# A change to a kernel

A Trainium2 kernel in raw Bass. Each change is traced through the code before it is run; then its result is given, and at the end why.

## The inputs

From the reference program:

~~~python
D_MODEL = 1024
BATCH = 1
SEQ = 512
DEPTH = 1
CHUNK = 64
N_MEM = 256
EPS = 1e-6
ROPE_THETA = 10000.0
NEG = -1e30
A_HEADS = 4
A_DK = 64
A_DV = 2 * A_DK
A_QK_W = A_HEADS * 2 * A_DK
A_WIDTH = A_HEADS * A_DV
Q_BLOCK = 128
B_HEADS = 8
B_DH = 64
B_WIDTH = B_HEADS * B_DH
B_LEFT_CHUNKS = 8
B_MAX_REL = 256
X_HEADS = 4
X_DH = D_MODEL // X_HEADS
D_FF = -(-(8 * D_MODEL) // (3 * 256)) * 256
OFF_QA = 0
OFF_KA = OFF_QA + A_QK_W
OFF_VA = OFF_KA + A_QK_W
OFF_QB = OFF_VA + A_WIDTH
OFF_KB = OFF_QB + B_WIDTH
OFF_VB = OFF_KB + B_WIDTH
OFF_GA = OFF_VB + B_WIDTH
OFF_GB = OFF_GA + D_MODEL
IN_COLS = OFF_GB + D_MODEL
GRID_W = 64
CTX_LEN = 256
D_HYENA = 512
D_GLA = D_MODEL - D_HYENA
GLA_HEADS = 4
GLA_DK = D_GLA // 2
GLA_DV = D_GLA
GLA_HEAD_DK = GLA_DK // GLA_HEADS
GLA_HEAD_DV = GLA_DV // GLA_HEADS
GATE_RANK = 16
GATE_NORMALIZER = 16.0
GLA_CHUNK = 64
SHORT_CONV = 3
FILTER_EMB = 33
FILTER_BANDS = (FILTER_EMB - 1) // 2
FILTER_HIDDEN = 64
FAST_DECAY_PCT = 0.3
def setup_inputs(seed=0):
    out = dict(first_inputs(seed))
    for name, value in second_inputs(seed + 1).items():
        if name != "x":
            out[name + "_2"] = value
    return out
def setup_inputs(seed=0):
    import zlib
    import numpy as np
    out = dict(_drawn_inputs(seed))
    spreads = {}
    factors = {'lam_k1': 3.595,
     'lam_q2': 3.807,
     'rel_bias': 8.0,
     'norm_cross_g': 8.0,
     'norm_mem_g': 6.595,
     'ctx_2': 3.68,
     'c_ctx_2': 4.791,
     'conv_b_2': 3.777,
     'gk_b_fwd_2': 8.0,
     'gk_w_bwd_2': 3.787,
     'gk_b_bwd_2': 8.0,
     'gla_norm_2': 8.0,
     'norm_ffn_g': 5.65,
     'norm_mlp_2': 3.799}
    for name, (base, spread) in spreads.items():
        noise = np.random.default_rng([zlib.crc32(name.encode()), seed]).standard_normal(out[name].shape)
        drawn = base * np.exp(spread * noise) if base else spread * noise
        out[name] = __import__('jax').numpy.asarray(drawn.astype(out[name].dtype))
    for name, factor in factors.items():
        out[name] = (out[name] * factor).astype(out[name].dtype)
    return out
~~~

## The kernel

This version passes the check below. Parts that the changes do not touch are left out, as marked.

~~~python
from contextlib import ExitStack
import concourse.bass as bass
import numpy as np
from concourse import mybir
ALU = mybir.AluOpType
ACT = mybir.ActivationFunctionType
AX = mybir.AxisListType
F32 = mybir.dt.float32
F32R = mybir.dt.float32r
P = 128
D = 1024
DT = D // P
S = 512
ST = S // P
MEM = 256
EPS = 1e-6
# ... lines 17 to 19 left out
A_HEADS, A_DK = 4, 64
B_HEADS, B_DH = 8, 64
X_HEADS = 4
# ... lines 23 to 26 left out
MAX_REL = 256
REL = 2 * MAX_REL + 1
# ... lines 29 to 40 left out
SLOTS = 3
SLAB_KT = 8
VEC_ROWS = [("norm_mix_g", 8), ("norm_cross_g", 8), ("norm_mem_g", 8), ("norm_ffn_g", 8),
# ... lines 44 to 47 left out
VEC_AT, _at = {}, 0
for _name, _n in VEC_ROWS:
    VEC_AT[_name] = _at
    _at += _n
VECS = _at
VEC_SPLIT = VEC_AT["b_ada_2"]
class Stage:
    def __init__(self, name, n, kt, source, unroll=3):
        self.name, self.n, self.kt, self.source, self.unroll, self.base = name, n, kt, source, unroll, 0
class Pos:
    def __init__(self, stage, it, j, lo):
        self.it, self.j, self.lo = it, j, lo
        self.pair = it * (stage.unroll // 2) + (lo + j) // 2
        self.i = it * stage.unroll + (lo + j)
        b = stage.base + lo + j
        self.slot = b % SLOTS
        self.turn = it * (stage.unroll // SLOTS) + b // SLOTS
        self.u = self.i + stage.base
def each_unit(eng, stage, body, lo=0, hi=None):
    hi = stage.n if hi is None else hi
    k = stage.unroll
    start = lo
    if stage.base + lo < SLOTS:
        for j in range(k):
            body(Pos(stage, 0, j, lo))
        start = lo + k
    n = (hi - start) // k
    if n >= 2:
        with eng.Fori(0, n, 1) as it:
            for j in range(k):
                body(Pos(stage, it, j, start))
        start += n * k
    for j in range(hi - start):
        body(Pos(stage, j // k, j % k, start))
class Own:
    def __init__(self, eng, sem):
        self.eng, self.sem, self.n, self.at = eng, sem, 0, 0
# ... lines 85 to 89 left out
    def step(self, ins):
        self.mark(ins)
        self.settle()
# ... lines 93 to 96 left out
def build(nc, t, out):
    ctx = ExitStack()
    with ctx:
        top = [16512]
        def place(name, shape, dt=F32, at=None):
# ... lines 102 to 107 left out
        def sem(name):
            return ctx.enter_context(nc.semaphore(name))
# ... lines 110 to 114 left out
        hH = place("hH", [P, DT, S], F32R)
        hL = place("hL", [P, DT, S], F32R)
        r_at = top[0]
        r = place("r", [P, S])
        acc = place("acc", [P, S])
        tmp = [place(f"tmp{i}", [P, S]) for i in range(4)]
        ident = place("ident", [P, P])
        ones = place("ones", [P, P])
        swap = place("swap", [P, P])
        anti = place("anti", [P, P])
        vec = place("vec", [P, VECS])
# ... lines 126 to 129 left out
        lam_parts = place("lam_parts", [P, 4, A_DK])
# ... lines 131 to 136 left out
        def z(name, kb, shape, dt=F32):
            return place(name, shape, dt, at=Z + int(kb * 1024))
        def hz(name, kb, shape, dt=F32):
            return place(name, shape, dt, at=h_at + int(kb * 1024))
        qA = z("qA", 0, [P, 4, S])
        kA = z("kA", 8, [P, 4, S])
        qB = z("qB", 16, [P, 4, S])
# ... lines 144 to 148 left out
        rope = z("rope", 64, [P, 2, S])
        vecload = z("vecload", 68, [P, 2, P])
        bias_t = z("bias_t", 80, [P, B_HEADS, S])
# ... lines 152 to 154 left out
        rel_ext = z("rel_ext", 16, [B_HEADS, 768])
# ... lines 156 to 166 left out
        rm = z("rm", 88, [P, MEM])
        kc = z("kc", 48, [P, DT, MEM])
        vc = z("vc", 56, [P, 2, D])
        qc = z("qc", 64, [P, DT, S])
        oH = z("oH", 0, [P, DT, S], F32R)
        oL = z("oL", 16, [P, DT, S], F32R)
# ... lines 173 to 176 left out
        ctxtok = z("ctxtok", 88, [P, 2, D])
        ctxT = z("ctxT", 96, [P, DT, MEM])
        rc = z("rc", 88, [P, MEM])
# ... lines 180 to 237 left out
        ps = ctx.enter_context(nc.psum_tensor("ps", [P, 8, S], F32))
        def bank(i, n=S, m=P):
            return ps[0:m, i, 0:n]
# ... lines 241 to 294 left out
        for s_ in stages:
            s_.base = total
            total += s_.n
        st = {s_.name: s_ for s_ in stages}
# ... lines 299 to 303 left out
        unit_done = sem("unit_done")
        bank_free = sem("bank_free")
        res = {n: sem("res_" + n) for n in
               ("rope", "up", "out", "co", "gu", "dn2", "wo", "m1", "m2_3")}
        tok_in, const_in, vec_in, lam_in, rope_in, rel_in = (
            sem(n) for n in ("tok_in", "const_in", "vec_in", "lam_in", "rope_in", "rel_in"))
        vec_t, vec_ok, x_t, x_sq, x_c, x_acc, stat_sum, stat_v, stat_r = (
            sem(n) for n in ("vec_t", "vec_ok", "x_t", "x_sq", "x_c", "x_acc", "stat_sum",
                             "stat_v", "stat_r"))
        silu_c, rel_ok, rel_out, rel_back, rel_mm, bias_ok = (
            sem(n) for n in ("silu_c", "rel_ok", "rel_out", "rel_back", "rel_mm", "bias_ok"))
        rot_done, roped, v_turned, v_kept, sig_done = (
            sem(n) for n in ("rot_done", "roped", "v_turned", "v_kept", "sig_done"))
        cond_ok, mod_in, mod_mm, lam_exp, lam_ok = (
            sem(n) for n in ("cond_ok", "mod_in", "mod_mm", "lam_exp", "lam_ok"))
        row_out = [sem(f"row_out{i}") for i in range(4)]
        scored, maxed, exped, normed, turned, kept, pv_done, pv_out = (
            {k: sem(f"{k}_{n}") for k in "abc"} for n in
            ("scored", "maxed", "exped", "normed", "turned", "kept", "pv_done", "pv_out"))
        head_sq, head_mm, head_v, head_r = (sem(n) for n in ("head_sq", "head_mm", "head_v", "head_r"))
# ... lines 324 to 330 stand in the diff
        kend_mm, kend_kept, state_mm, state_ok, fb_mm, att_ok, o_mm, o_sq = (
            sem(n) for n in ("kend_mm", "kend_kept", "state_mm", "state_ok", "fb_mm", "att_ok", "o_mm", "o_sq"))
        gh_mm, gh_v, gh_r, gh_y = (sem("gla_head_" + n) for n in ("mm", "v", "r", "y"))
        f_mm, f_arg, f_sin, f_out = (sem("filt_" + n) for n in ("mm", "arg", "sin", "out"))
        ab_done, ab_sq, ab_h, ab_l, nrm_mm, nrm_v, nrm_r = (
            sem(n) for n in ("ab_done", "ab_sq", "ab_h", "ab_l", "nrm_mm", "nrm_v", "nrm_r"))
        w_ok, wt_mm, wt_h, wt_l, y_t, y_h, y_l, yt_mm, y2_ok = (
            sem(n) for n in ("w_ok", "wt_mm", "wt_h", "wt_l", "y_t", "y_h", "y_l", "yt_mm", "y2_ok"))
        fin_h, fin_t, fin_c, fin_out = (sem(n) for n in ("fin_h", "fin_t", "fin_c", "fin_out"))
        STATS = ["x", "mem", "cross", "ctx", "ffn", "fin1", "mix2", "mlp2", "fin2"]
        stat_no = {n: i for i, n in enumerate(STATS)}
        def wide(a):
            return a[:].rearrange("p (a b) c -> p a (b c)", a=2)
        def vcol(name, i=0):
            c = VEC_AT[name]
            if isinstance(i, int):
                return vec[:, c + i:c + i + 1]
            return vec[:, c:c + 8][:, bass.ds(i, 1)]
        ATT = {"a": (A_HEADS * ST, 2, 3), "b": (B_HEADS * ST, 3, 4), "c": (X_HEADS * ST, 3, 4)}
        def keys_of(kind, qt):
            return 2 if kind == "c" else qt + 1
        block = ctx.enter_context(nc.Block())
        CONSTS_IN = 16 * 2 + 5
        @block.sync
        def _(sp):
            sp.dma_start(ident[:], t["k_square"][0]).then_inc(tok_in, 16)
# ... lines 357 to 362 stand in the diff
                        sp.wait_ge(low_done, pos.u - (SLOTS - 1))
                    dst = wide(raw[pos.slot]) if stage.name == "ada" else raw[pos.slot][:, 0:stage.kt, 0:width(stage)]
                    sp.dma_start(dst, stage.source(pos)).then_inc(slab_in[pos.slot], 16)
                each_unit(sp, stage, load, lo, hi)
            for name in ("rope", "va", "qkb", "vb", "gate"):
                stream(st[name])
            sp.wait_ge(const_in, CONSTS_IN)
            for d, name in enumerate(("gk_w_fwd_2", "gk_w_bwd_2")):
                sp.dma_start(gate_w[d * RANK:(d + 1) * RANK, d, :], t[name][0]).then_inc(gate_in, 16)
            stream(st["ada"])
            stream(st["up"], 0, 3)
            sp.wait_ge(pv_out["b"], B_HEADS // 2)
# ... lines 375 to 407 left out
        def _(pool):
# ... lines 409 to 416 left out
            pool.dma_start(hankel[:], bass.AP(bias_dram, MAX_REL - P + 1, [[1, P], [768, B_HEADS], [1, S]])).then_inc(rel_back, 16)
            def low(stage):
                n = width(stage)
                def one(pos):
                    pool.wait_ge(high_done, pos.u + 1)
                    pool.tensor_tensor(WL[pos.slot][:, 0:stage.kt, 0:n], raw[pos.slot][:, 0:stage.kt, 0:n],
                                       WH[pos.slot][:, 0:stage.kt, 0:n].bitcast(F32),
                                       ALU.subtract).then_inc(low_done, 1)
                each_unit(pool, stage, one)
            for stage in stages:
                low(stage)
# ... lines 428 to 444 stand in the diff
                    act.wait_ge(result or unit_done, value)
                n = width(s_)
                act.activation(WH[slot][:, 0:s_.kt, 0:n], raw[slot][:, 0:s_.kt, 0:n],
                               ACT.Copy).then_inc(high_done, 1)
            def follow(stage, after=None, result=None, lo=0):
                def inner(pos):
                    high(stage, pos.slot, pos.turn + 1, result, pos.u + 1)
                    if after:
                        after(pos)
                inside = max(lo, stage.n - SLOTS)
                if inside > lo and stage.n > SLOTS:
                    each_unit(act, stage, inner, lo, inside)
                for i in range(max(inside, lo), stage.n):
                    pos = Pos(stage, i // stage.unroll, i % stage.unroll, 0)
                    high_at(stage.base + i + SLOTS, result)
                    if after:
                        after(pos)
            def high_at(u, result=None):
                if u < len(all_units):
                    high(all_units[u][0], u % SLOTS, u // SLOTS, result, u - SLOTS + 1)
            def prep_tile(n, n0, k, dst, squares):
                act.wait_ge(x_t, n0 + k + 1)
                if k >= 2:
                    act.wait_ge(x_acc, n0 + k - 1)
                act.activation(dst, bank(3 + k % 2, n), ACT.Copy).then_inc(x_c, 1)
                act.wait_ge(x_c, n0 + k + 1)
                act.activation(squares[k % 2][:, 0:n], dst, ACT.Square).then_inc(x_sq, 1)
            def prep(tiles, n0, keep):
                for k in range(DT):
                    prep_tile(tiles * P, n0, k, keep[:, k, :], tmp[2:4])
            def stat(name, dst, n=S):
                act.wait_ge(stat_v, stat_no[name] + 1)
                act.activation(dst[:, 0:n], tmp[3][:, 0:n], ACT.Sqrt).then_inc(stat_r, 1)
            def finish(stat_name):
                stat(stat_name, r)
                for k in range(DT):
                    act.wait_ge(fin_t, k + 1)
                    act.activation(final[:, :, k * P:(k + 1) * P],
                                   bank(3 + k % 2).rearrange("p (t c) -> p t c", c=P), ACT.Copy).then_inc(fin_c, 1)
# ... lines 484 to 498 stand in the diff
                    act.wait_ge(v_turned, n0 + i + 1)
                    act.activation(dst[:, 0:tt, i * P:(i + 1) * P],
                                   bank(5 + (n0 + i) % 2, tt * P).rearrange("p (t c) -> p t c", c=P),
                                   ACT.Copy).then_inc(v_kept, 1)
                return one
            def values(stage, dst, n0, tt=ST):
# ... lines 505 to 525 left out
            def attend(kind):
                items, lag, ahead = ATT[kind]
                comps = 2 if kind == "a" else 1
                for s_ in range(items + lag):
                    if s_ < items:
# ... lines 531 to 533 left out
                        for c in range(comps):
                            j = 2 * (n % 2) + c
                            if kind == "a":
                                src, dst = bank(3 + j, nk), pA[n % 2][:, c, 0:nk]
                                if n >= 2:
                                    act.wait_ge(turned["a"], n - 1)
                                scale = A_DK ** -0.5
                            elif kind == "b":
                                src, dst, scale = pB[n % 4][:, 0:nk], pB[n % 4][:, 0:nk], 1.0
                            else:
                                src, dst, scale = bank(3 + n % 4, nk), pC[n % 4][:, 0:nk], 1.0 / 16
# ... lines 545 to 553 left out
                    if m >= 0:
                        h, qt = m // ST, m % ST
                        kn = keys_of(kind, qt)
                        act.wait_ge(turned[kind], m + 1)
                        if h >= 2:
                            act.wait_ge(pv_done[kind], h - 1)
                        dst = (pcT if kind == "c" else attT)[h % 2]
# ... lines 561 to 588 stand in the diff
                if (pos.lo + pos.j) % 2 == 0:
                    act.wait_ge(bank_free, pos.u + 1)
                    act.activation(tmp[pos.slot][:], tmp[pos.slot][:], ACT.Silu).then_inc(silu_done, 1)
            follow(st["gu"], silu)
            for name in ("dn0", "dn1", "dn2"):
                follow(st[name])
            act.wait_ge(stat_v, stat_no["fin1"] + 1)
            act.activation(r[:], tmp[2][:], ACT.Sqrt).then_inc(stat_r, 1)
# ... lines 597 to 701 left out
        def _(pe):
            def prep_tile(src, tiles, n0, k):
                if k >= 2:
                    pe.wait_ge(x_c, n0 + k - 1)
                for i in range(tiles):
                    ins = pe.transpose(ps[:, 3 + k % 2, i * P:(i + 1) * P], src[:, i, k * P:(k + 1) * P], ident[:])
                ins.then_inc(x_t, 1)
            def prep(src, tiles, n0):
                for k in range(DT):
                    prep_tile(src, tiles, n0, k)
            def stat(name, ready, value, n=S):
                pe.wait_ge(ready, value)
                pe.matmul(bank(7, n), ones[:], acc[:, 0:n], start=True, stop=True).then_inc(stat_sum, 1)
            def unit(pos, stage, rh, rl, n=S, m=P, extra=None):
                pe.wait_ge(low_done, pos.u + 1)
                if not isinstance(pos.u, int) or pos.u >= SLOTS:
                    pe.wait_ge(bank_free, pos.u - (SLOTS - 1))
                for dst, rh_, rl_, n_ in [(bank(pos.slot, n, m), rh, rl, n)] + ([extra(pos)] if extra else []):
                    k = 0
                    for w, a in ((WH, rh_), (WH, rl_), (WL, rh_)):
                        for q in range(stage.kt):
                            ins = pe.matmul(dst, w[pos.slot][:, q, 0:m], a[:, q, :], start=(k == 0),
                                            stop=(k == 3 * stage.kt - 1))
                            k += 1
                ins.then_inc(unit_done, 1)
            def opening(name, rh, rl, order, ready, group):
                stage = st[name]
                first = [Pos(stage, 0, j, 0) for j in range(group)]
                pe.wait_ge(low_done, stage.base + group)
                if stage.base:
                    pe.wait_ge(bank_free, stage.base - SLOTS + group)
                for c, (value, q) in enumerate(order):
                    if value:
                        pe.wait_ge(ready, value)
                    for pos in first:
                        for e, (w, a) in enumerate(((WH, rh), (WH, rl), (WL, rh))):
                            ins = pe.matmul(bank(pos.slot), w[pos.slot][:, q, :], a[:, q, :],
                                            start=(c == 0 and e == 0), stop=(c == stage.kt - 1 and e == 2))
                        if c == stage.kt - 1:
                            ins.then_inc(unit_done, 1)
            def after_opening(name, rh, rl, order, ready, group=1):
                opening(name, rh, rl, order, ready, group)
                units(name, rh, rl, S, group)
            def tiles(n0=0, n=DT):
                return [(n0 + k + 1, k) for k in range(n)]
            def units(name, rh, rl, n=S, lo=0, hi=None):
                stage = st[name]
                each_unit(pe, stage, lambda pos: unit(pos, stage, rh, rl, n), lo, hi)
            def finish(stat_name):
                for k in range(DT):
# ... lines 752 to 754 left out
                    for i in range(ST):
                        ins = pe.transpose(ps[:, 3 + k % 2, i * P:(i + 1) * P], tmp[k % 2][:, i * P:(i + 1) * P], ident[:])
                    ins.then_inc(fin_t, 1)
            pe.wait_ge(tok_in, 32)
# ... lines 759 to 770 stand in the diff
                for b in range(ST):
                    d = ST - 1 - b
                    ins = pe.matmul(ps[:, 5 + h % 2, b * P:(b + 1) * P], hankel[:, h, d * P:(d + 1) * P],
                                    anti[:], start=(b == 0), stop=True, skip_group_check=True)
                ins.then_inc(rel_mm, 1)
            stage = st["rope"]
            for i in range(stage.n + 1):
                if i == 0:
                    opening("rope", hH, hL, tiles(), h_ok, 2)
# ... lines 780 to 805 left out
            def ada(i):
                u = st["ada"].base + i
                pe.wait_ge(low_done, u + 1)
                if i % 4 == 0 and i:
                    pe.wait_ge(bank_free, u)
                for q in range(2):
                    for w in (WH, WL):
                        k = 2 * (i % 4) + q
                        ins = pe.matmul(bank(1, S, 4), cR[:, k, :], wide(w[u % SLOTS])[:, q, :],
                                        start=(k == 0 and w is WH), stop=(k == DT - 1 and w is WL))
# ... lines 816 to 822 stand in the diff
                        q = slice(qt * P, (qt + 1) * P)
                        if kind == "a":
                            if n >= 2:
# ... lines 826 to 832 left out
                        elif kind == "b":
# ... lines 834 to 836 left out
                            ins = pe.matmul(bank(3 + n % 4, nk), qB[rows, h // 2, q], kB[rows, h // 2, 0:nk],
                                            start=True, stop=True)
                        else:
                            if n >= 4:
                                pe.wait_ge(exped["c"], n - 3)
                            for j in range(2):
# ... lines 843 to 849 stand in the diff
                        pe.wait_ge(normed[kind], m + 1)
                        if m >= 2:
                            pe.wait_ge(kept[kind], m - 1)
                        src = {"a": lambda c: pA[m % 2][:, 0, c], "b": lambda c: pB[m % 4][:, c],
                               "c": lambda c: pC[m % 4][:, c]}[kind]
# ... lines 855 to 861 stand in the diff
                            if h >= 1:
                                pe.wait_ge(pv_out["c"], 2 * h)
                            for j in range(2):
# ... lines 865 to 867 left out
                        else:
                            if kind == "a":
                                if h >= 1:
                                    pe.wait_ge(pv_out["a"], h)
                                v, c, rows = vA, slice(h * P, (h + 1) * P), slice(0, P)
                            else:
                                if h >= 2 and h % 2 == 0:
                                    pe.wait_ge(pv_out["b"], h // 2)
                                v, c, rows = vB, slice(h * B_DH, (h + 1) * B_DH), slice(64 * (h % 2), 64 * (h % 2) + 64)
                            for b in range(ST):
# ... lines 878 to 883 stand in the diff
            pe.wait_ge(bias_ok, B_HEADS + 1)
            pe.wait_ge(cond_ok, 1)
# ... lines 886 to 899 stand in the diff
            pe.wait_ge(mod_in, 16)
            for c in range(4):
                ins = pe.transpose(ps[:, 5, c * 48:(c + 1) * 48], mod_rows[:, c, :], ident[0:48, 0:48])
            ins.then_inc(mod_mm, 1)
            opening("out", mgH, mgL, tiles(), res["up"], 1)
            pe.wait_ge(x_acc, 2 * DT)
            pe.matmul(bank(6, MEM), ones[:], mem_acc[:], start=True, stop=True).then_inc(stat_sum, 1)
            units("out", mgH, mgL, S, 1)
            units("mk", memH, memL, MEM, 0, 3)
# ... lines 909 to 922 stand in the diff
            pe.wait_ge(res["gu"], 15)
            units("dn0", fH[:, 0:8], fL[:, 0:8])
            units("dn1", fH[:, 8:15], fL[:, 8:15])
            pe.wait_ge(res["gu"], FT)
            units("dn2", fH[:, 15:22], fL[:, 15:22])
            stat("fin1", res["dn2"], DT)
            pe.matmul(bank(6), ones[:], acc2[:], start=True, stop=True).then_inc(stat_sum, 1)
# ... lines 930 to 1048 left out
            for c in range(HT):
                for tt in range(HT):
                    for j in range(2):
                        src = (tmp[tt][:] if j == 0 else decay[:, tt, :])[:, c * P:(c + 1) * P]
# ... lines 1053 to 1084 left out
        def _(dve):
# ... lines 1086 to 1088 left out
            def stat(name, n=S, at=7):
                dve.wait_ge(stat_sum, stat_no[name] + 1)
                own.step(dve.tensor_scalar(tmp[3][:, 0:n], bank(at, n), 1.0 / D, EPS, ALU.mult, ALU.add))
                dve.reciprocal(tmp[3][:, 0:n], tmp[3][:, 0:n]).then_inc(stat_v, 1)
            def split(src, dh, dl):
                own.step(dve.tensor_scalar(dh, src, 1.0, None, ALU.mult))
                return dve.tensor_tensor(dl, src, dh.bitcast(F32), ALU.subtract)
            def prep(tiles, n0):
                n = tiles * P
                own.step(dve.memset(acc[:], 0.0))
                for k in range(DT):
                    dve.wait_ge(x_sq, n0 + k + 1)
                    dve.tensor_tensor(acc[:, 0:n], acc[:, 0:n], tmp[2 + k % 2][:, 0:n], ALU.add).then_inc(x_acc, 1)
                    dve.wait_ge(x_acc, n0 + k + 1)
            def finish(stat_name, g):
                stat(stat_name)
                dve.wait_ge(stat_r, stat_no[stat_name] + 1)
                for k in range(DT):
                    if k >= 2:
                        dve.wait_ge(fin_t, k - 1)
                    dve.scalar_tensor_tensor(tmp[k % 2][:], x[:, k, :], vcol(g, k), r[:], ALU.mult, ALU.mult).then_inc(fin_h, 1)
            dve.wait_ge(rel_in, 16)
            dve.tensor_copy(rel_ext[:, REL:768], rel_ext[:, REL - 1:REL].to_broadcast([B_HEADS, 768 - REL])).then_inc(rel_ok, 1)
# ... lines 1112 to 1119 stand in the diff
                if k >= 2:
                    dve.wait_ge(h_ok, k - 1)
                own.step(dve.tensor_scalar(tmp[k % 2][:], x[:, k, :], vcol("norm_mix_g", k), None, ALU.mult))
                split(tmp[k % 2][:], hH[:, k, :], hL[:, k, :]).then_inc(h_ok, 1)
            dve.wait_ge(h_ok, DT)
            dve.wait_ge(lam_in, 64)
            for c in range(2):
                own.step(dve.tensor_tensor(lam_parts[:, 2 * c, :], lam_parts[:, 2 * c, :], lam_parts[:, 2 * c + 1, :], ALU.mult))
                dve.reduce_sum(lam_s[:, c:c + 1], lam_parts[:, 2 * c, :], AX.X).then_inc(lam_ok, 1)
# ... lines 1129 to 1149 left out
            def times_r(stage, dst, rr=r, n=S, buffers=None):
                def one(pos):
                    dve.wait_ge(unit_done, pos.u + 1)
                    if buffers:
                        buffers(pos)
                    dve.tensor_tensor(dst(pos), bank(pos.slot, n), rr[:, 0:n], ALU.mult).then_inc(bank_free, 1)
                return one
# ... lines 1157 to 1169 left out
            for half, dst in ((0, qB), (4, kB)):
                for i in range(4):
                    u = st["qkb"].base + half + i
                    dve.wait_ge(unit_done, u + 1)
                    dve.tensor_tensor(dst[:, i, :], bank(u % SLOTS), r[:], ALU.mult).then_inc(bank_free, 1)
            values("vb", 4)
            stage = st["gate"]
            def gate_buffer(pos):
                if not isinstance(pos.i, int) or pos.i >= SLOTS:
                    dve.wait_ge(sig_done, pos.i - (SLOTS - 1))
            each_unit(dve, stage, times_r(stage, lambda pos: tmp[pos.slot][:], buffers=gate_buffer), 0, 3)
# ... lines 1181 to 1187 stand in the diff
                        k = 2 * (n % 4)
                        dve.wait_ge(scored[kind], n + 1)
                        if kind == "a":
                            own.step(dve.tensor_reduce(tiny[:, k:k + 2], ps[:, 3 + 2 * (n % 2):5 + 2 * (n % 2), 0:nk], AX.X, ALU.max))
                            dve.tensor_scalar(tiny[:, k:k + 2], tiny[:, k:k + 2], -(A_DK ** -0.5), None, ALU.mult).then_inc(maxed[kind], 1)
                        elif kind == "b":
                            if n >= 4:
                                dve.wait_ge(turned["b"], n - 3)
                            own.step(dve.tensor_tensor_reduce(
                                out=pB[n % 4][:, 0:nk], in0=bank(3 + n % 4, nk), in1=bias_t[:, h, S - nk:S],
                                scale=float(B_DH) ** -0.5, scalar=-3.0e38, op0=ALU.add, op1=ALU.max,
# ... lines 1199 to 1204 left out
                    if 0 <= n < items:
# ... lines 1206 to 1208 left out
                        if kind == "a":
                            own.step(dve.reciprocal(tiny[:, 8 + k:10 + k], tiny[:, 8 + k:10 + k]))
                            own.step(dve.tensor_scalar(pA[n % 2][:, 1, 0:nk], pA[n % 2][:, 1, 0:nk], tiny[:, 9 + k:10 + k],
                                                       lam_s[:, 7:8], ALU.mult, ALU.mult))
                            dve.scalar_tensor_tensor(pA[n % 2][:, 0, 0:nk], pA[n % 2][:, 0, 0:nk], tiny[:, 8 + k:9 + k],
                                                     pA[n % 2][:, 1, 0:nk], ALU.mult, ALU.add).then_inc(normed[kind], 1)
                        else:
# ... lines 1216 to 1223 stand in the diff
                            dve.tensor_copy(qA[:, h, :], bank(0)).then_inc(pv_out["a"], 1)
                        elif kind == "b" and h % 2 == 1:
                            dve.wait_ge(pv_done["b"], h + 1)
                            dve.tensor_copy(qB[:, h // 2, :], bank(0)).then_inc(pv_out["b"], 1)
                        elif kind == "c":
                            dve.wait_ge(pv_done["c"], h + 1)
                            for j in range(2):
                                own.step(dve.tensor_copy(tmp[j][:], bank(j)))
                                own.step(dve.tensor_scalar(oH[:, 2 * h + j, :], tmp[j][:], 1.0, None, ALU.mult))
# ... lines 1233 to 1256 stand in the diff
                own.mark(dve.tensor_scalar(m, m, vcol("norm_mem_g", k), None, ALU.mult))
                own.settle()
                own.step(split(m, memH[:, k, :], memL[:, k, :]))
                dve.tensor_tensor(mem_acc[:], mem_acc[:], mem_sq[k % 2][:], ALU.add).then_inc(x_acc, 1)
                dve.wait_ge(x_acc, 8 + k + 1)
            own.step(dve.memset(mem_acc[:], 0.0))
            for k in range(DT):
                for half in range(2):
                    u = st["up"].base + 2 * k + half
                    dve.wait_ge(unit_done, u + 1)
                    dve.tensor_tensor(tmp[2 * half][:], bank(u % SLOTS), gates[:, half * DT + k, :], ALU.mult).then_inc(bank_free, 1)
# ... lines 1268 to 1274 left out
            def residual(stage, scale=None, g=None, squares=True, done=None, second=None):
                per = (4 if g else 4 if second else 1) if squares else 0
                if squares:
                    own.step(dve.memset(acc[:], 0.0))
                n0 = own.n
                def one(pos):
                    own.group(n0, pos.i, per)
                    xm = x[:, bass.ds(pos.i, 1), :][:, 0]
                    dve.wait_ge(unit_done, pos.u + 1)
                    if scale is None:
                        dve.tensor_tensor(xm, bank(pos.slot), xm, ALU.add).then_inc(bank_free, 1)
                    else:
                        dve.scalar_tensor_tensor(xm, bank(pos.slot), scale(pos.i), xm, ALU.mult, ALU.add).then_inc(bank_free, 1)
                    taken(pos.u)
                    if not squares:
                        return
                    own.mark(dve.tensor_tensor(tmp[0][:], xm, xm, ALU.mult))
                    if second:
                        own.step(dve.tensor_scalar(tmp[1][:], xm, vcol(second, pos.i), None, ALU.mult))
                        own.step(dve.tensor_tensor(tmp[1][:], tmp[1][:], tmp[1][:], ALU.mult))
                        own.mark(dve.tensor_tensor(acc2[:], acc2[:], tmp[1][:], ALU.add))
                    if g is None:
                        own.settle()
                        dve.tensor_tensor(acc[:], acc[:], tmp[0][:], ALU.add).then_inc(res[done], 1)
                        dve.wait_ge(res[done], pos.i + 1)
                        return
                    own.step(dve.tensor_scalar(tmp[1][:], xm, vcol(g, pos.i), None, ALU.mult))
                    own.mark(dve.tensor_tensor(acc[:], acc[:], tmp[0][:], ALU.add))
                    h_, l_ = (y_[:, bass.ds(pos.i, 1), :][:, 0] for y_ in (hH, hL))
                    split(tmp[1][:], h_, l_).then_inc(res[done], 1)
                    dve.wait_ge(res[done], pos.i + 1)
                each_unit(dve, stage, one)
                own.leave(n0 + per * stage.n)
            dve.wait_ge(mod_mm, 1)
            for c in range(2):
                own.step(dve.tensor_tensor(mod[:, :, c], ps[:, 5, c * 48:(c + 1) * 48],
                                           vec[:, VEC_AT["b_ada_2"]:VEC_AT["b_ada_2"] + 48], ALU.add))
                ins = dve.tensor_tensor(mod[:, :, c], ps[:, 5, (2 + c) * 48:(3 + c) * 48], mod[:, :, c], ALU.add)
# ... lines 1313 to 1321 stand in the diff
            stat("cross")
            each_unit(dve, stage, one, 3)
# ... lines 1324 to 1340 stand in the diff
            n0 = own.n
            def swiglu(pos):
                dve.wait_ge(unit_done, pos.u + 1)
                if (pos.lo + pos.j) % 2 == 0:
                    dve.tensor_tensor(tmp[pos.slot][:], bank(pos.slot), r[:], ALU.mult).then_inc(bank_free, 1)
                else:
                    own.group(n0, pos.pair, 2)
                    dve.tensor_tensor(tmp[3][:], bank(pos.slot), r[:], ALU.mult).then_inc(bank_free, 1)
# ... lines 1349 to 1529 left out
            def conv(tile, dst):
                src = hy[:, tile, :]
# ... lines 1532 to 1614 left out
            for name, q in (("m1_0", 0), ("m1_1", 1), ("m2_0", 0), ("m1_2", 2), ("m2_1", 1), ("m1_3", 3),
# ... lines 1616 to 1618 left out
                else:
                    residual(st[name], lambda i: mod[:, 40:48, 0][:, bass.ds(i, 1)], squares=(q == 3),
                             done="m2_3" if q == 3 else None)
# ... lines 1622 to 1676 left out
    for i, (shape, dtype) in enumerate(_OUTS):
# ... lines 1678 to 1683 left out
~~~

## The check

Each version is built for the chip and then run in the instruction-level simulator with its race detector on. The run must end, and the outputs must be finite and agree with the reference within bounds. A version can fail by a data race, a semaphore race, a deadlock, NaN or inf, wrong values, a read of memory that it has not written, or a refusal by the build. The simulator fills memory that was never written with NaN and refuses most reads of bytes that still belong to an earlier tile. The race detector takes semaphore waits and drains, with what follows from them, as order. Queue order serves between TensorE's matmuls and transposes, except in the row-tile case below; on another engine it does not order a compute instruction's write after an earlier compute instruction's read, whatever the distance. It also counts as data races, when nothing orders them, two engines on one PSUM bank and 32-partition quadrant, reads included; two matmuls from different row tiles of one tiling mode into one bank and quadrant; and two Pool instructions in which different Q7 cores both read or both write the same 16 partitions, the cores being counted from each operand's start partition. A wait on an engine's compute instruction covers its earlier compute instructions. Most reads of SBUF or PSUM bytes last written under another tensor's name are refused, padding included.

## Change 1, to the kernel above

~~~diff
--- before.py
+++ after.py
@@ -324,7 +324,7 @@
         y_ok, silu_done, mem_in, own_v, own_a, mod_ok = (
             sem(n) for n in ("y_ok", "silu_done", "mem_in", "own_v", "own_a", "mod_ok"))
         ctx_in, gate_in, gla_in, filt_in = (sem(n) for n in ("ctx_in", "gate_in", "gla_in", "filt_in"))
-        h_ok = sem("h_ok")
+        h_ok, y_high, head_n = sem("h_ok"), sem("y_high"), sem("head_n")
         md_t, md_h, md_ok = (sem(n) for n in ("md_t", "md_h", "md_ok"))
         g_mm, g_y, g_ln, g_cum, g_ex, g_arg, g_ex2, g_qk, g_done = (
             sem("gla_" + n) for n in ("mm", "y", "ln", "cum", "ex", "arg", "ex2", "qk", "done"))
@@ -357,6 +357,17 @@
             sp.dma_start(tok[:], t["x"][0].rearrange("(t p) d -> p t d", p=P)).then_inc(tok_in, 16)
             for k, dst in enumerate((swap, anti)):
                 sp.dma_start(dst[:], t["k_square"][1 + k]).then_inc(const_in, 16)
+            sp.dma_start(rel_ext[:, 0:REL], t["rel_bias"][0]).then_inc(rel_in, 16)
+            for name, n in VEC_ROWS:
+                c = VEC_AT[name]
+                side, c = (0, c) if c < VEC_SPLIT else (1, c - VEC_SPLIT)
+                src = t[name]
+                while len(src.shape) > 1:
+                    src = src.rearrange("a b -> (a b)") if len(src.shape) == 2 else src.rearrange("a b c -> (a b c)")
+                sp.dma_start(vecload[c:c + n, side, :], src.rearrange("(n p) -> n p", p=P)).then_inc(vec_in, 16)
+            sp.dma_start(rope[:], t["k_rope"].rearrange("a p s -> p a s")).then_inc(rope_in, 16)
+            for k, name in enumerate(("lam_q1", "lam_k1", "lam_q2", "lam_k2")):
+                sp.dma_start(lam_parts[:, k, :], t[name][0].partition_broadcast(P)).then_inc(lam_in, 16)
             def stream(stage, lo=0, hi=None):
                 def load(pos):
                     if not isinstance(pos.u, int) or pos.u >= SLOTS:
@@ -428,17 +439,6 @@
         @block.scalar
         def _(act):
             own = Own(act, own_a)
-            act.dma_start(rel_ext[:, 0:REL], t["rel_bias"][0]).then_inc(rel_in, 16)
-            for name, n in VEC_ROWS:
-                c = VEC_AT[name]
-                side, c = (0, c) if c < VEC_SPLIT else (1, c - VEC_SPLIT)
-                src = t[name]
-                while len(src.shape) > 1:
-                    src = src.rearrange("a b -> (a b)") if len(src.shape) == 2 else src.rearrange("a b c -> (a b c)")
-                act.dma_start(vecload[c:c + n, side, :], src.rearrange("(n p) -> n p", p=P)).then_inc(vec_in, 16)
-            act.dma_start(rope[:], t["k_rope"].rearrange("a p s -> p a s")).then_inc(rope_in, 16)
-            for k, name in enumerate(("lam_q1", "lam_k1", "lam_q2", "lam_k2")):
-                act.dma_start(lam_parts[:, k, :], t[name][0].partition_broadcast(P)).then_inc(lam_in, 16)
             def high(s_, slot, turn, result=None, value=None):
                 act.wait_ge(slab_in[slot], turn * 16 + 16)
                 if value is not None:
@@ -484,15 +484,15 @@
             for u in range(SLOTS):
                 high(st["rope"], u, 0)
             prep(ST, 0, x)
+            stat("x", r)
+            for h in range(B_HEADS):
+                act.wait_ge(rel_mm, h + 1)
+                act.activation(bias_t[:, h, :], bank(5 + h % 2), ACT.Copy, scale=float(B_DH) ** 0.5).then_inc(bias_ok, 1)
             act.wait_ge(vec_ok, 1)
             act.activation(cS[:, :, 0], vec[:, VEC_AT["c_2"]:VEC_AT["c_2"] + DT], ACT.Silu).then_inc(silu_c, 1)
             act.activation(cS[:, :, 1], vec[:, VEC_AT["c_ctx_2"]:VEC_AT["c_ctx_2"] + DT], ACT.Silu).then_inc(silu_c, 1)
             act.wait_ge(lam_ok, 2)
             act.activation(lam_s[:, 2:4], lam_s[:, 0:2], ACT.Exp).then_inc(lam_exp, 1)
-            stat("x", r)
-            for h in range(B_HEADS):
-                act.wait_ge(rel_mm, h + 1)
-                act.activation(bias_t[:, h, :], bank(5 + h % 2), ACT.Copy, scale=float(B_DH) ** 0.5).then_inc(bias_ok, 1)
             follow(st["rope"])
             def keep_v(dst, n0, which, tt=ST):
                 def one(i):
@@ -561,28 +561,36 @@
                         act.activation(dst[:, 0:kn, qt * P:(qt + 1) * P],
                                        bank((7, 2)[m % 2], kn * P).rearrange("p (t c) -> p t c", c=P),
                                        ACT.Copy).then_inc(kept[kind], 1)
+                    if kind == "b" and s_ % ST == 0 and s_ // ST < A_HEADS:
+                        h = s_ // ST
+                        act.wait_ge(head_v, h + 1)
+                        act.activation(tmp[h][:], tmp[h][:], ACT.Sqrt).then_inc(head_r, 1)
             attend("a")
             attend("b")
+            act.wait_ge(pv_out["b"], B_HEADS // 2)
+            act.wait_ge(head_n, 1)
+            for k in range(DT):
+                act.activation(hH[:, k, :], (qA if k < 4 else qB)[:, k % 4, :], ACT.Copy).then_inc(y_high, 1)
             for i in range(4):
                 act.wait_ge(row_out[i], 16 * 3)
             act.dma_start(mod_rows[:], mod_dram[:, :].rearrange("c (m p) -> m c p", p=P)).then_inc(mod_in, 16)
-            for h in range(A_HEADS):
-                act.wait_ge(head_v, h + 1)
-                act.activation(tmp[h][:], tmp[h][:], ACT.Sqrt).then_inc(head_r, 1)
             for i in range(2 * DT):
                 high_at(st["up"].base + i + SLOTS)
                 if i % 2 and i > 1:
                     prep_tile(MEM, 8, i // 2 - 1, mem_t[(i // 2 - 1) % 2][:], mem_sq)
             prep_tile(MEM, 8, DT - 1, mem_t[(DT - 1) % 2][:], mem_sq)
+            stat("mem", rm, MEM)
             follow(st["out"])
-            stat("mem", rm, MEM)
             stat("cross", r)
             follow(st["mk"])
             values(st["mv"], vc, 8, 2)
-            follow(st["cq"])
+            for i in range(DT):
+                high_at(st["cq"].base + i + SLOTS)
+                if i:
+                    prep_tile(MEM, 16, i - 1, ctxT[:, i - 1, :], tmp[2:4])
+            prep_tile(MEM, 16, DT - 1, ctxT[:, DT - 1, :], tmp[2:4])
+            stat("ctx", rc, MEM)
             attend("c")
-            prep(2, 16, ctxT)
-            stat("ctx", rc, MEM)
             follow(st["co"])
             stat("ffn", r)
             def silu(pos):
@@ -759,12 +767,11 @@
             prep(tok, ST, 0)
             pe.wait_ge(const_in, CONSTS_IN)
             pe.wait_ge(vec_in, 16 * len(VEC_ROWS))
-            pe.transpose(ps[:, 5, 0:VEC_SPLIT], vecload[0:VEC_SPLIT, 0, :], ident[0:VEC_SPLIT, 0:VEC_SPLIT])
+            pe.transpose(ps[:, 0, 0:VEC_SPLIT], vecload[0:VEC_SPLIT, 0, :], ident[0:VEC_SPLIT, 0:VEC_SPLIT])
             n = VECS - VEC_SPLIT
-            pe.transpose(ps[:, 6, 0:n], vecload[0:n, 1, :], ident[0:n, 0:n]).then_inc(vec_t, 1)
+            pe.transpose(ps[:, 1, 0:n], vecload[0:n, 1, :], ident[0:n, 0:n]).then_inc(vec_t, 1)
             stat("x", x_acc, DT)
             pe.wait_ge(rel_back, 16)
-            pe.wait_ge(vec_ok, 1)
             for h in range(B_HEADS):
                 if h >= 2:
                     pe.wait_ge(bias_ok, h - 1)
@@ -816,7 +823,7 @@
                 ins.then_inc(unit_done, 1)
             def attend(kind):
                 items, lag, _ahead = ATT[kind]
-                for s_ in range(items + lag + 1):
+                for s_ in range(items + lag + 2):
                     if s_ < items:
                         n, h, qt = s_, s_ // ST, s_ % ST
                         nk = keys_of(kind, qt) * P
@@ -843,7 +850,12 @@
                                 ins = pe.matmul(bank(3 + n % 4, nk), qc[:, 2 * h + j, q], kc[:, 2 * h + j, :],
                                                 start=(j == 0), stop=(j == 1))
                         ins.then_inc(scored[kind], 1)
-                        if kind != "c":
+                        head = s_ // ST if kind == "b" and s_ % ST == 0 and s_ // ST < A_HEADS else None
+                        if head is not None:
+                            pe.wait_ge(head_sq, head + 1)
+                            pe.wait_ge(bank_free, st["ada"].base + A_HEADS * ST + s_)
+                            pe.matmul(bank(1), ones[:], tmp[head][:], start=True, stop=True).then_inc(head_mm, 1)
+                        elif kind != "c":
                             ada(s_ + (0 if kind == "a" else A_HEADS * ST))
                     m = s_ - lag
                     if 0 <= m < items:
@@ -855,7 +867,7 @@
                         for b in range(keys_of(kind, m % ST)):
                             ins = pe.transpose(ps[:, (7, 2)[m % 2], b * P:(b + 1) * P], src(slice(b * P, (b + 1) * P)), ident[:])
                         ins.then_inc(turned[kind], 1)
-                    if m >= 1 and m % ST == 0:
+                    if m >= ST and m % ST == 1:
                         h = m // ST - 1
                         pe.wait_ge(kept[kind], ST * (h + 1))
                         if kind == "c":
@@ -878,6 +890,9 @@
                                 ins = pe.matmul(ps[rows, 0, b * P:S], v[:, b, c], attT[h % 2][:, b, b * P:S],
                                                 start=(b == 0), stop=True, skip_group_check=True)
                         ins.then_inc(pv_done[kind], 1)
+                    if s_ < items and head is not None:
+                        pe.wait_ge(head_v, head + 1)
+                        ada(A_HEADS * ST + s_)
             pe.wait_ge(bank_free, st["ada"].base)
             pe.wait_ge(roped, 8)
             pe.wait_ge(v_kept, 8)
@@ -886,14 +901,15 @@
             attend("a")
             pe.wait_ge(pv_out["a"], A_HEADS)
             attend("b")
-            for h in range(A_HEADS):
-                pe.wait_ge(head_sq, h + 1)
-                pe.matmul(bank(3 + h), ones[:], tmp[h][:], start=True, stop=True).then_inc(head_mm, 1)
-            pe.wait_ge(y_ok, 2)
-            pe.wait_ge(mem_in, 16)
             stage = st["up"]
             for i in range(2 * DT):
                 c = slice(4 * (i % 2), 4 * (i % 2) + 4)
+                if i == 0:
+                    opening("up", hH[:, c], hL[:, c], tiles(0, 4), y_ok, 1)
+                    continue
+                if i == 1:
+                    pe.wait_ge(y_ok, DT)
+                    pe.wait_ge(mem_in, 16)
                 unit(Pos(stage, i // 6, i % 6, 0), stage, hH[:, c], hL[:, c])
                 if i % 2:
                     prep_tile(memtok, 2, 8, i // 2)
@@ -909,14 +925,19 @@
             stat("cross", res["out"], DT)
             units("mk", memH, memL, MEM, 3)
             values("mv", memH, memL, 8, MEM)
-            units("cq", hH, hL)
+            for i in range(DT):
+                unit(Pos(st["cq"], i // 3, i % 3, 0), st["cq"], hH, hL)
+                if i == 1:
+                    pe.wait_ge(ctx_in, 16)
+                if i:
+                    prep_tile(ctxtok, 2, 16, i - 1)
+            prep_tile(ctxtok, 2, 16, DT - 1)
+            stat("ctx", x_acc, 3 * DT, MEM)
             pe.wait_ge(bank_free, st["co"].base)
             pe.wait_ge(v_kept, 16)
             attend("c")
-            pe.wait_ge(ctx_in, 16)
-            prep(ctxtok, 2, 16)
-            stat("ctx", x_acc, 3 * DT, MEM)
-            after_opening("co", oH, oL, tiles(), pv_out["c"])
+            pe.wait_ge(pv_out["c"], 2 * X_HEADS)
+            units("co", oH, oL)
             opening("gu", hH, hL, tiles(), res["co"], 1)
             stat("ffn", res["co"], DT)
             units("gu", hH, hL, S, 1)
@@ -1112,8 +1133,8 @@
             prep(ST, 0)
             stat("x")
             dve.wait_ge(vec_t, 1)
-            own.step(dve.tensor_copy(vec[:, 0:VEC_SPLIT], ps[:, 5, 0:VEC_SPLIT]))
-            own.step(dve.tensor_copy(vec[:, VEC_SPLIT:VECS], ps[:, 6, 0:VECS - VEC_SPLIT]))
+            own.step(dve.tensor_copy(vec[:, 0:VEC_SPLIT], ps[:, 0, 0:VEC_SPLIT]))
+            own.step(dve.tensor_copy(vec[:, VEC_SPLIT:VECS], ps[:, 1, 0:VECS - VEC_SPLIT]))
             dve.tensor_scalar(vcol("subln_g"), vcol("subln_g"), 1.0 - LAM_INIT, None, ALU.mult).then_inc(vec_ok, 1)
             dve.wait_ge(vec_ok, 1)
             for k in range(DT):
@@ -1181,7 +1202,7 @@
             each_unit(dve, stage, times_r(stage, lambda pos: tmp[pos.slot][:], buffers=gate_buffer), 3)
             def attend(kind):
                 items, lag, _ahead = ATT[kind]
-                for s_ in range(items + 1 + (lag + ST + 3)):
+                for s_ in range(items + lag + 5):
                     if s_ < items:
                         n, h, qt = s_, s_ // ST, s_ % ST
                         nk = keys_of(kind, qt) * P
@@ -1216,8 +1237,19 @@
                             own.step(dve.reciprocal(tiny[:, 8 + k:9 + k], tiny[:, 8 + k:9 + k]))
                             p = (pB if kind == "b" else pC)[n % 4][:, 0:nk]
                             dve.tensor_scalar(p, p, tiny[:, 8 + k:9 + k], None, ALU.mult).then_inc(normed[kind], 1)
-                    m = s_ - lag - 2
-                    if m >= 1 and m % ST == 0 and m // ST <= items // ST:
+                    if kind == "b" and s_ % ST == 0 and s_ // ST < A_HEADS:
+                        h = s_ // ST
+                        dve.wait_ge(head_mm, h + 1)
+                        own.step(dve.tensor_scalar(tmp[h][:], bank(1), 1.0 / P, EPS, ALU.mult, ALU.add))
+                        dve.reciprocal(tmp[h][:], tmp[h][:]).then_inc(head_v, 1)
+                    if kind == "b" and s_ % ST == 2 and s_ // ST < A_HEADS:
+                        h = s_ // ST
+                        dve.wait_ge(head_r, h + 1)
+                        ins = dve.scalar_tensor_tensor(qA[:, h, :], qA[:, h, :], vcol("subln_g"), tmp[h][:], ALU.mult, ALU.mult)
+                        if h == A_HEADS - 1:
+                            ins.then_inc(head_n, 1)
+                    m = s_ - lag - 3
+                    if m >= ST and m % ST == 1 and m // ST <= items // ST:
                         h = m // ST - 1
                         if kind == "a":
                             dve.wait_ge(pv_done["a"], h + 1)
@@ -1233,24 +1265,15 @@
                                 dve.tensor_tensor(oL[:, 2 * h + j, :], tmp[j][:], oH[:, 2 * h + j, :].bitcast(F32),
                                                   ALU.subtract).then_inc(pv_out["c"], 1)
             attend("a")
-            attend("b")
             dve.wait_ge(pv_out["a"], A_HEADS)
             for h in range(A_HEADS):
                 dve.tensor_tensor(tmp[h][:], qA[:, h, :], qA[:, h, :], ALU.mult).then_inc(head_sq, 1)
-            dve.wait_ge(pv_out["b"], B_HEADS // 2)
-            for k in range(4):
-                ins = split(qB[:, k, :], hH[:, 4 + k, :], hL[:, 4 + k, :])
-            ins.then_inc(y_ok, 1)
-            for h in range(A_HEADS):
-                dve.wait_ge(head_mm, h + 1)
-                own.step(dve.tensor_scalar(tmp[h][:], bank(3 + h), 1.0 / P, EPS, ALU.mult, ALU.add))
-                dve.reciprocal(tmp[h][:], tmp[h][:]).then_inc(head_v, 1)
-            for h in range(A_HEADS):
-                dve.wait_ge(head_r, h + 1)
-                own.step(dve.scalar_tensor_tensor(qA[:, h, :], qA[:, h, :], vcol("subln_g"), tmp[h][:], ALU.mult, ALU.mult))
-                ins = split(qA[:, h, :], hH[:, h, :], hL[:, h, :])
-            ins.then_inc(y_ok, 1)
-            dve.wait_ge(y_ok, 2)
+            attend("b")
+            for k in range(DT):
+                dve.wait_ge(y_high, k + 1)
+                dve.tensor_tensor(hL[:, k, :], (qA if k < 4 else qB)[:, k % 4, :], hH[:, k, :].bitcast(F32),
+                                  ALU.subtract).then_inc(y_ok, 1)
+            dve.wait_ge(y_ok, DT)
             def memory_tile(k):
                 m = mem_t[k % 2][:]
                 dve.wait_ge(x_sq, 8 + k + 1)
@@ -1313,9 +1336,13 @@
                 if c == 0:
                     own.step(ins)
             ins.then_inc(mod_ok, 1)
-            residual(st["out"], g="norm_cross_g", done="out")
             stat("mem", MEM, 6)
             dve.wait_ge(stat_r, 2)
+            residual(st["out"], g="norm_cross_g", done="out")
+            def context_tile(k):
+                dve.wait_ge(x_sq, 16 + k + 1)
+                dve.tensor_tensor(acc[:, 0:MEM], acc[:, 0:MEM], tmp[2 + k % 2][:, 0:MEM], ALU.add).then_inc(x_acc, 1)
+                dve.wait_ge(x_acc, 16 + k + 1)
             stage = st["mk"]
             one = times_r(stage, lambda pos: kc[:, bass.ds(pos.i, 1), :][:, 0], rm, MEM)
             each_unit(dve, stage, one, 0, 3)
@@ -1324,17 +1351,23 @@
             values("mv", 8, rm, MEM)
             dve.wait_ge(stat_r, 3)
             stage = st["cq"]
-            each_unit(dve, stage, times_r(stage, lambda pos: qc[:, bass.ds(pos.i, 1), :][:, 0]))
+            own.step(dve.memset(acc[:], 0.0))
+            for i in range(DT + 1):
+                if i < DT:
+                    u = stage.base + i
+                    dve.wait_ge(unit_done, u + 1)
+                    dve.tensor_tensor(qc[:, i, :], bank(u % SLOTS), r[:], ALU.mult).then_inc(bank_free, 1)
+                if i:
+                    context_tile(i - 1)
+            stat("ctx", MEM)
+            dve.wait_ge(stat_r, stat_no["ctx"] + 1)
             attend("c")
-            prep(2, 16)
-            stat("ctx", MEM)
             for c, (name, m, col) in enumerate((("norm_mix_2", 8, 0), ("norm_mix_2", 8, 1), ("norm_mlp_2", 32, 0))):
                 own.mark(dve.scalar_tensor_tensor(gain[:, c, :], mod[:, m:m + DT, col], 1.0,
                                                   vec[:, VEC_AT[name]:VEC_AT[name] + DT], ALU.add, ALU.mult))
             own.settle()
             c = VEC_AT["norm_final_g"]
             own.step(dve.tensor_tensor(gain[:, 3, :], gain[:, 0, :], vec[:, c:c + DT], ALU.mult))
-            dve.wait_ge(stat_r, stat_no["ctx"] + 1)
             residual(st["co"], g="norm_ffn_g", done="co")
             stat("ffn")
             dve.wait_ge(stat_r, stat_no["ffn"] + 1)
~~~

### Trace

**Step 1. Inventory.**
- Semaphores `y_high` and `head_n` are added.
- The `rel_ext`, `vecload`, `rope` and `lam_parts` DMAs move from ACT to SP.
- ACT runs `stat("x", r)` and the bias copies before the silu and lambda work.
- In ACT attend b, Sqrt of `tmp[h]` runs at steps 0, 4, 8, 12. Eight copies into `hH` follow, ahead of the `row_out` waits.
- ACT `stat("mem")` precedes `follow(st["out"])`. Context tiles interleave with cq, and `stat("ctx")` precedes attend c.
- PE puts the vec transposes in banks 0 and 1 and drops a `vec_ok` wait. Head sums use bank 1. The pv step moves to `m % ST == 1`. `up` gets an opening, cq interleaves context, and co becomes plain `units`.
- DVE mirrors all of this: vec copies, heads in attend b, `pv_out` at lag+3, `hL` from `y_high`, stats moved, context tiles in cq.

**Step 2. Opening DMAs.** No wait precedes them on SP, and the totals for `rel_in`, `vec_in`, `rope_in` and `lam_in` are unchanged. `rope` holds 64–68 K of Z, `vecload` starts at 68 K and `rel_ext` at 16 K. Consumers still wait for full counts.

**Step 3. Vec in banks 0 and 1.** Can the rope opening overwrite them before DVE copies? `opening("rope", ..., tiles(), h_ok, 2)` waits `h_ok >= 1` before its first matmul. DVE raises `h_ok` only after `dve.wait_ge(vec_ok, 1)`, and both copies are before that. The rel matmuls use banks 5 and 6, which now hold nothing from vec, so the dropped wait guarded nothing there. ACT's bias copies need `rel_mm`, and PE needs `rel_back` and `bias_ok`. Neither needs ACT's silu or lambda, so there is no cycle.

**Step 4. Attend bounds.**
- Kind a, lag 2: PE pv at m=5,9,13,17 is steps 7,11,15,19 of range 20. DVE at m=s-5 is steps 10,14,18,22 of range 23. PE step 11 waits `pv_out["a"]` 1, given at DVE step 10.
- Kind b, lag 3: the last PE m=33 is step 36 of 37; DVE step 39 of 40. PE head 2 is step 16 and waits `pv_out["b"]` 1, from DVE m=9, step 15. That needs `pv_done` 2, from PE step 12.
- Kind c: PE m=17 is step 20 of 21, DVE step 23 of 24. PE step 12 waits `pv_out["c"]` 2, given at DVE step 11.
- ACT overwrites `attT[h % 2]` at m=8 after `pv_done` 1, which PE gave at m=5.

The counts close everywhere.

**Step 5. Head sums in bank 1.** At b step 4, PE scores item 4, then waits `head_sq` 2 and `bank_free >= ada.base + 20`. This is the wait `ada(20)` made at this spot, so the previous row group is out of bank 1. The matmul raises `head_mm`. DVE reads bank 1, inverts `tmp[1]` and raises `head_v`. Only then does PE run `ada(20)`, after `pe.wait_ge(head_v, head + 1)`. Its start=True begins a fresh group, so the foreign sum cannot leak into it.

Could this lock? Between matmul and `ada(20)`, PE transposes m=1 with `normed` 2, from earlier DVE work. DVE's head block needs only `head_mm`. ACT may wait for `ada(20)`'s `unit_done` in omitted lines, and this needs `head_v` from DVE, not ACT step 4. DVE step 6 waits `head_r` 2, which ACT raises at the end of step 4 after `turned` 2 from PE step 4. At step 12, PE's pv m=9 needs `kept` 8, which ACT gave at step 10. No cycle appears. The evacuation of ada rows is in omitted lines; every gap where it can sit precedes the new head blocks on both engines.

**Step 6. `tmp` and `qA` hazards.** Squares now overwrite `tmp` before attend b. ACT's gate reads of `tmp` precede its attend a Exps, and DVE has waited on ACT results there. The in-place write of `qA[:, h, :]` follows its own read by the square: `head_sq` → PE → `head_mm` → DVE orders it. The multiply is followed by `head_n` at h=3, which covers h=0..2. DVE's later reads of `qA` and its new writes to `tmp[0]` and `tmp[2]` come after `y_high`, which is after ACT's `head_n` wait.

**Step 7. `hH`, `hL`, `up`.** ACT writes `hH` after `pv_out["b"] >= 4`, which follows `pv_done` 8, so attention scratch laid over that region is finished for PE, DVE and ACT. If row staging lay in tiles 0–3, the old path through `row_out` protected it and the new one does not. Its placement is omitted, and tiles 4–7 were never so protected. DVE fills `hL[:, k, :]` after `y_high` k+1. The opening waits `y_ok` 1..4 for tiles 0..3, and unit 1 waits 8. Its `bank_free` value, base-2, equals what `unit` asks at i=0. Banks 0–2 are free once `y_ok` 1 is seen. ACT's F32R copy form is the one `high` uses for `WH`.

**Step 8. Memory statistic.** PE issues it after the out opening. ACT has already converted out units 0..2 via `high_at(up.base + i + 3)`, i=15, so `low_done` is met. DVE now takes stat 2 before `residual`; PE does not need a residual for it. ACT then starts `follow(st["out"])`. Order mem, cross, ctx still matches `STATS`. `rm` is written earlier, at 88 K; `bias_t` there is finished, and part of what else lies there is omitted.

**Step 9. Context inside cq.** Trip i=1: PE unit 1, `ctx_in`, tile 0 into bank 3. Trip 3: tile 2 waits `x_c` 17, from ACT trip 1. DVE trip 3 does qc 3, then context tile 2. PE unit 5 needs `bank_free` base+3, from DVE trip 2. All dependencies point backward. Final `x_acc` is 24.

Does ACT's Square into `tmp[3]` race with its own `stat("cross")` read? Queue order would not save it, but `act.wait_ge(x_c, n0 + k + 1)` waits on a later ACT instruction, which covers the Sqrt. DVE's `memset(acc)` follows `stat_sum` 3, past PE's read. Bank 7's ctx sum is read by DVE before `normed["c"]`, which guards the first transpose. Score banks 3 and 4 are clear by `x_acc` 24.

The SP lines that load `ctxtok` are omitted. It overlaps `rm` (both at 88 K), so that load must follow mv; if it followed the cq stream, PE would stop at i=1. The printed lines show neither. `ctxT` and `rc` now live through attend c, and the places of `pC` and `pcT` are omitted too.

**Step 10. co.** `pe.wait_ge(pv_out["c"], 2 * X_HEADS)` is 8, the sum of two increments per head. It frees banks 0 and 1 and completes `oH` and `oL`. ACT had converted co units 0..2 at cq trips 5..7. `residual` waits by unit as before.

**Step 11. Weighing.** No printed line yields a race, a lock or a wrong count. The riskiest printed access is the head sum sharing bank 1 with ada, closed by the `bank_free` wait before it and `pe.wait_ge(head_v, head + 1)` after it. The remaining risk is the unseen `ctx_in` load position and scratch placement, where a deadlock would be met first. The forecast is a pass.

Verdict before the run: it passes the check (chance of passing: 70 in 100).

### Result

The version passed the check.

## Why change 1 passed

A near version failed with a data race:

~~~text
PsumBankConflict: PSUM bank conflict (core 0): DVE READ(ps) and the earlier PE WRITE(ps) both use PSUM bank 1, partitions 0-31, and nothing orders them: the earlier instruction is PE instruction #2633 and engine DVE is only synchronized with PE instructions through #2622.
Prior Instruction I-6878 :  PE Matmult out=[dt.float32@ps_set+512:[[4096, 128], [1, 512]]] in=[dt.float32r@oL_123_set+1536:[[4096, 128], [1, 512]], dt.float32r@WH1_53_set+384:[[1024, 128], [1, 128]]] start_tensor_calc=False stop_tensor_calc=False tile_size=(128, 128) tile_position=(0, 0) 
[cut]
~~~

From that version to this one:

~~~diff
--- before.py
+++ after.py
@@ -937,5 +937,6 @@
             pe.wait_ge(v_kept, 16)
             attend("c")
-            after_opening("co", oH, oL, tiles(), pv_out["c"])
+            pe.wait_ge(pv_out["c"], 2 * X_HEADS)
+            units("co", oH, oL)
             opening("gu", hH, hL, tiles(), res["co"], 1)
             stat("ffn", res["co"], DT)
~~~

The most fragile place is PE's exit from `attend("c")`. DVE takes each head's result with `dve.tensor_copy(tmp[j][:], bank(j))`, j = 0 and 1, while co's units write `bank(pos.slot)`. The message puts a co matmul in bank 1, reading `WH1`.

In the kernel before the change, PE ran context prep and `stat("ctx", x_acc, 3 * DT, MEM)` between attention and co. DVE raised those increments after its own `attend("c")`, so its bank reads were finished. The change moves that work into cq and the order goes with it.

`pe.wait_ge(pv_out["c"], 2 * X_HEADS)` replaces it: 4 heads times 2 increments is 8, the last one after head 3's copies from banks 0 and 1.

The near version used `after_opening("co", oH, oL, tiles(), pv_out["c"])`, which starts at count 1. PE already holds 6 from head 3's own `pe.wait_ge(pv_out["c"], 2 * h)`, so tiles 0 to 5 may go at once. The reported matmul reads `oL` at offset 1536, tile 3, which needs only 4. The DVE read is likely head 3's copy of `bank(1)`; the message does not name its instruction.

The check's rule decides: two engines on one PSUM bank and quadrant need an order. The Trainium skill's PSUM page describes the same collision as a hardware error. Chip behaviour was not run.

The trace in hindsight. The forecast was right. Step 10 decided it: the wait for 8 "frees banks 0 and 1 and completes `oH` and `oL`". It did not note that the moved context sum had been the former guard, and step 11 ranked the head sum in bank 1 as riskier. One side remark in step 9 is false if it means a hang: a `ctxtok` load issued right after the cq stream would not by itself stop PE for good at i=1. With PE units 0 and 1 done, ACT converts unit 4 before its first context tile and Pool lowers it, so `low_done` reaches base+5. That is all the load of cq's last unit waits for, so SP could go on to the context load. The forecast did not depend on this.

Steps 5, 7, 8 and 9 rested partly on left-out lines: where ada rows are evacuated, where row staging and attention scratch lie, what shares 88 K with `rm`, and when `ctxtok` is loaded. The pass settles that none of these makes a reported race or a hang in this version.

To carry over. When work between two phases moves away, check which of its waits also kept PE off PSUM banks that DVE was still reading. An opening that waits tile by tile for operands does not show that its destination bank has been drained, unless the count it first waits for is raised only after the last read of that bank is done.
